# A change to a kernel

A Trainium2 kernel in raw Bass for eight cores. Each change is traced through the code before it is run; then its result is given, and at the end why.

## The inputs

From the reference program:

~~~python
D_MODEL = 1024
BATCH = 4
SEQ = 8192
DEPTH = 1
CHUNK = 64
MIX_WIDTH = D_MODEL
CONV_WIDTH = MIX_WIDTH // 2
CONV_GROUPS = 8
CONV_K = 3
GMLP_WIDTH = MIX_WIDTH - CONV_WIDTH
GMLP_HEADS = 8
GMLP_HEAD_DIM = GMLP_WIDTH // GMLP_HEADS
GMLP_BLOCK = 128
D_FF = 4 * D_MODEL
IN_PROJ = 3 * CONV_WIDTH + 2 * GMLP_WIDTH
EPS = 1e-6
kernel_name = "hybrid_conv_gmlp_parallel_block"
def setup_inputs(seed: int = 0) -> dict:
    key = jax.random.key(seed)
    ks = jax.random.split(key, 16)
    f32 = jnp.float32
    nrm = lambda k, shape, scale: (jax.random.normal(k, shape, f32) * scale)
    return {
        "x": jax.random.normal(ks[0], (BATCH, SEQ, D_MODEL), f32),
        "norm1_g": 1.0 + nrm(ks[1], (DEPTH, D_MODEL), 0.02),
        "w_in": nrm(ks[2], (DEPTH, D_MODEL, IN_PROJ), D_MODEL ** -0.5),
        "conv_w": nrm(ks[3], (DEPTH, CONV_WIDTH, CONV_K), CONV_K ** -0.5),
        "gmlp_ln_g": 1.0 + nrm(ks[4], (DEPTH, GMLP_WIDTH), 0.02),
        "gmlp_ln_b": nrm(ks[5], (DEPTH, GMLP_WIDTH), 0.02),
        "gmlp_ws": nrm(ks[6], (DEPTH, GMLP_HEADS, GMLP_BLOCK, GMLP_BLOCK), GMLP_BLOCK ** -0.5),
        "gmlp_bs": 1.0 + nrm(ks[7], (DEPTH, GMLP_HEADS, GMLP_BLOCK), 0.02),
        "out_norm_conv_g": 1.0 + nrm(ks[8], (DEPTH, CONV_WIDTH), 0.02),
        "out_norm_gmlp_g": 1.0 + nrm(ks[9], (DEPTH, GMLP_WIDTH), 0.02),
        "w_out": nrm(ks[10], (DEPTH, MIX_WIDTH, D_MODEL), MIX_WIDTH ** -0.5),
        "norm2_g": 1.0 + nrm(ks[11], (DEPTH, D_MODEL), 0.02),
        "w_up": nrm(ks[12], (DEPTH, D_MODEL, D_FF), D_MODEL ** -0.5),
        "w_down": nrm(ks[13], (DEPTH, D_FF, D_MODEL), D_FF ** -0.5),
        "final_g": 1.0 + nrm(ks[14], (D_MODEL,), 0.02),
    }
~~~

## The kernel

This version passes the check below. Parts that the changes do not touch are left out, as marked.

~~~python
import contextlib
import random
import numpy as np
import concourse.bass as bass
import concourse.mybir as mybir
from concourse.bass_utils import run_bass_kernel_spmd
F32 = mybir.dt.float32
BF16 = mybir.dt.bfloat16
F16 = mybir.dt.float16
ALU = mybir.AluOpType
AF = mybir.ActivationFunctionType
NCORES = 8
D = 1024
SEQ = 8192
BATCH = 4
TOK = SEQ * BATCH // NCORES
MT = 512
NMT = TOK // MT
NGRP = NMT // 2
# ... lines 20 to 22 left out
KB = 1024
ENGS = ("pe", "act", "dve", "pool", "sp")
DMA_FIRST, DMA_LAT = 2.3, {"sp": 2.0, "act": 2.0, "pool": 3.5}
class Op:
    __slots__ = ("eng", "fn", "dma_key", "deps", "needs_inc", "sem", "semval", "waits", "idx", "occ", "dur",
# ... lines 28 to 32 left out
        self.ops, self.left, self.phys = [], 0, None
# ... lines 34 to 36 left out
    def keys(self):
        return [("ps", id(self))]
class Late:
    def __init__(self, bank, fn):
        self.bank, self.fn = bank, fn
    def rearrange(self, *a, **k):
        return Late(self.bank, lambda t: self.fn(t).rearrange(*a, **k))
    def ap(self):
        return self.fn(self.bank.phys)
def real(x):
    return x.ap() if isinstance(x, Late) else x
class Queues:
    def __init__(self, rate=310e3):
        self.rate, self.t, self.work = rate, DMA_FIRST, {"sp": [], "pool": []}
    def drain(self, work, until):
        t, end = self.t, {"sp": self.t, "pool": self.t}
        a, b = work["sp"], work["pool"]
        while (a or b) and t < until:
            heads = [q[0] for q in (a, b) if q]
            total = sum(h[1] for h in heads)
            step = min(min(h[0] / h[1] for h in heads) * total / self.rate, until - t)
# ... lines 58 to 65 left out
    def issue(self, eng, t, nbytes, weight):
# ... lines 67 to 69 left out
        self.work[eng].append([float(nbytes), weight])
        return self.drain({q: [list(x) for x in w] for q, w in self.work.items()}, 1e9)[eng] + DMA_LAT[eng]
class Sched:
    def __init__(self):
# ... lines 74 to 81 stand in the diff
        op.occ = occ
        op.dur = occ + 0.09 if dur is None else dur
        op.key, op.fixed = op.idx if key is None else key, key is not None
        op.banks = banks
        op.opens = None
        for b in banks:
            if not b.ops:
                op.opens = b
            b.ops.append(op)
            b.left += 1
# ... lines 92 to 116 stand in the diff
        draws = [{op: rnd.choice((0.0, 0.0, 1.0)) * rnd.uniform(1.0, 6.0) for op in dmas} for _ in range(6)]
        best = None
        for t in range(tries + 1):
# ... lines 120 to 141 left out
        for o, deps in best[2]:
# ... lines 143 to 147 left out
    def replay(self, order, late, lat=0.12):
        t_free = {e: 0.0 for e in ENGS}
        queues, cold, end = Queues(), 3.4, 0.0
        for o in order:
# ... lines 152 to 155 left out
            occ = o.occ
# ... lines 157 to 209 left out
    def place(self, ops, phys, lat=0.12):
# ... lines 211 to 282 left out
    def resolve(self):
        keys = []
        for op in self.ops:
            op.waits = [d for d in op.deps if not (d.eng == "pe" and op.eng == "pe")]
# ... lines 287 to 304 left out
    def emit(self, eng, e):
        waited = {}
        for op in self.by_eng[eng]:
            best = {}
            for d in op.waits:
                k = id(d.sem)
                if d.semval > best.get(k, (None, 0))[1]:
                    best[k] = (d.sem, d.semval)
            for k, (sem, val) in best.items():
                if waited.get(k, 0) >= val:
# ... lines 315 to 322 left out
class Arena:
    def __init__(self, nc, base):
        self.nc, self.base = nc, base
    def buf(self, name, off, shape, dt):
        esz = 4 if dt == F32 else 2
        n = int(np.prod(shape))
        t = self.nc.alloc_sbuf_tensor_at(name, [128] + list(shape), dt, offset=self.base + off)
        return Buf(t, off, n * esz // shape[0])
# ... lines 331 to 335 left out
    def keys(self, i=0, n=1):
        a = self.off + i * self.stride
        b = self.off + (i + n) * self.stride
        return [("sb", p) for p in range(a // KB, (b + KB - 1) // KB)]
def build_program():
    nc = bass.Bass("TRN2", target_bir_lowering=False)
# ... lines 342 to 348 stand in the diff
    wst_d = din("wst", [128, 8, 128])
    wv_d = din("wv", [128, 8, 512])
    wcxb_d = din("wcxb", [4, 128, 8 * 3 * 128])
    wu_d = din("wu", [128, 8, 512])
# ... lines 353 to 362 stand in the diff
        ar = Arena(nc, base)
        PS = [es.enter_context(nc.psum_tensor(f"PS{i}", [128, MT], F32)) for i in range(8)]
        PRM = ar.buf("PRM", 0, [NPRM], F32)
        ONESD = ar.buf("ONESD", 256, [128], BF16)
        ONESE = ar.buf("ONESE", 512, [128], BF16)
        ONE1 = ar.buf("ONE1", 768, [64], F16)
        SMALL = ar.buf("SMALL", 1 * KB, [64], F32)
        BIAS = ar.buf("BIAS", 2 * KB, [4, 128], F32)
# ... lines 371 to 405 stand in the diff
        CH = YB[:, 2, 0:4 * HW].rearrange("p (c j) -> p c j", c=4)
        ZH = YB[:, 3, 0:4 * HW].rearrange("p (c j) -> p c j", c=4)
        HQ = [ar.buf("HQ0", (o + 68) * KB, [8, HW], BF16), ar.buf("HQ1", (o + 69) * KB, [8, HW], F16)]
# ... lines 409 to 412 left out
        G1, G2, GF, GCONV, GGM, GLN, BLN, CW = 0, 8, 16, 24, 28, 32, 36, 40
        CONST, ONES = [("const",)], [("const0",)]
        def pcol(b, k):
            return PRM[:, b + k:b + k + 1]
        rot = {}
        def nxt(name, n):
            v = rot.get(name, 0)
            rot[name] = (v + 1) % n
            return v
        banks = []
        def bank8():
            return Bank(banks)
        def pe(bank, mms, reads):
            def fn(e):
                ins = None
                for (o_, l, r, st, sp) in mms:
                    ins = e.matmul(real(o_), lhsT=l, rhs=r, start=st, stop=sp, skip_group_check=True)
                return ins
            occ = sum(max(r.shape[-1], 64) for (_o, _l, r, _s, _p) in mms) / 2370.0
            S.add("pe", fn, reads=reads, writes=bank.keys(), occ=occ, dur=occ + 0.2, banks=[bank])
        def act(out, in_, func, reads, writes, n=MT, **kw):
            aps = sum(1 for v in kw.values() if not isinstance(v, (int, float)))
            S.add("act", lambda e: e.activation(out=out, in_=real(in_), func=func, **kw), reads=reads, writes=writes,
                  occ=(n / 1.2 + 100 + 70 * aps) / 1000, dur=(n / 1.2 + 290 + 70 * aps) / 1000,
                  banks=[in_.bank] if isinstance(in_, Late) else [])
        def dve(fn, reads, writes, n=MT, rate=1, src=None):
            S.add("dve", fn, reads=reads, writes=writes, occ=(n / rate + 90) / 960,
                  dur=(n / rate + 237) / 960, banks=[src.bank] if isinstance(src, Late) else [])
        def tt(out, in0, in1, op, reads, writes, n=MT, rate=1):
            dve(lambda e: e.tensor_tensor(out=out, in0=real(in0), in1=in1, op=op), reads, writes, n, rate, in0)
        def stt(out, in0, scalar, in1, op0, op1, reads, writes, n=MT):
            dve(lambda e: e.scalar_tensor_tensor(out=out, in0=real(in0), scalar=scalar, in1=in1, op0=op0, op1=op1),
                reads, writes, n + 53, 1, in0)
        def scale(ap, col, keys, n):
            dve(lambda e: e.tensor_scalar(out=ap, in0=ap, scalar1=col, scalar2=None, op0=ALU.mult), keys + CONST,
                keys, n, 4)
        def dma(eng, out, in_, reads, writes, dkey, nbytes, key=None, margin=0.5, packet=1.0):
            S.add(eng, lambda e: e.dma_start(out=out, in_=in_), reads=reads, writes=writes, dma_key=dkey,
                  nbytes=nbytes, occ=0.6 if eng == "sp" else 1.0, key=key, margin=margin, packet=packet)
        def rstd(out_ap, bank, n, writes, in_ap=None, reads=None):
            act(out_ap, bank[:, 0:n] if in_ap is None else in_ap, AF.Ln,
                (bank.keys() if reads is None else reads) + ONES, writes, n=n, bias=EPST, scale=1.0)
            act(out_ap, out_ap, AF.Exp, writes, writes, n=n, scale=-0.5)
        def halve(q, n):
            h = n // 2
            tt(q[:, 0:h, :], q[:, 0:h, :], q[:, h:n, :], ALU.add, q.keys(0, n), q.keys(0, h), n=h * MT, rate=2)
# ... lines 459 to 465 stand in the diff
            while n > rows:
                halve(q, n)
# ... lines 468 to 502 stand in the diff
            pe(bank, [(bank[:, 0:HW], ONESD[:, :], SQH[:, k, :], k == 0, k == 7) for k in range(8)],
               HQ[0].keys() + ONES)
            rstd(RSH, bank, HW, YB.keys(1))
            tt(HH, XH, RSH.unsqueeze(1).broadcast_to([128, 8, HW]), ALU.mult, YB.keys(0, 2), HQ[1].keys(), n=8 * HW)
# ... lines 507 to 513 left out
        def stage_v(m):
# ... lines 515 to 527 left out
            for t in range(4):
                act(VH[:, t, :], banks[t][:, :], AF.Identity, banks[t].keys() + [("lnr",)], VH.keys(t),
                    scale=LNR[:, t:t + 1])
# ... lines 531 to 537 stand in the diff
                              for k in range(k0, k0 + nk)], h.keys(k0, nk) + w.keys(k0, nk))
            act(Z[:, c, 128:640], bC[:, :], AF.Identity, bC.keys(), Z.keys(c))
            tt(Z[:, c, 128:640], bX[:, :], Z[:, c, 128:640], ALU.mult, bX.keys() + Z.keys(c), Z.keys(c))
            act(YA[:, c, :], Z[:, c, 128:640], AF.Identity, Z.keys(c) + CONST, YA.keys(c), scale=pcol(CW, 3 * c + 2))
            for i in (1, 0):
                stt(YA[:, c, :], Z[:, c, 126 + i:638 + i], pcol(CW, 3 * c + i), YA[:, c, :], ALU.mult, ALU.add,
# ... lines 544 to 550 stand in the diff
            pe(bS, [(bS[64 * hh:64 * hh + 64, t * 128:(t + 1) * 128],
                     VH[:, t, (2 * c + hh) * 64:(2 * c + hh + 1) * 64], WST[:, 2 * c + hh, :], True, True)
# ... lines 553 to 555 left out
            bias_b = BIAS[:, c, :].unsqueeze(1).broadcast_to([128, 4, 128])
            stt(YB[:, c, :].rearrange("p (t i) -> p t i", t=4), bS[:, :].rearrange("p (t i) -> p t i", t=4),
# ... lines 558 to 564 stand in the diff
                tt(YN[:, quad, :, :], src[:, :, ts], rs[:, ts].unsqueeze(1).broadcast_to([128, 4, MT // 2]), ALU.mult,
# ... lines 566 to 591 stand in the diff
               p.keys(0) + p.keys(3, 2), p.keys(3) + p.keys(5), n=8 * n, rate=2)
            tt(p[:, 6, :, :], p[:, 1, :, :], p[:, 5, :, :], ALU.add, p.keys(1) + p.keys(5), p.keys(6), n=4 * n, rate=2)
        def combine(p, dst, src, dkeys, reads, margin):
            i, lkey, skey = dkeys
            dma("pool", p[:, 0:4, :, :], src[i % 16].rearrange("p (a k n) -> p a k n", a=4, k=4), reads,
# ... lines 597 to 634 stand in the diff
            h2_sums()
        def h2_sums():
            tsum(lambda i, j, d: H2[:, i:j:d, :, :], h2k, 4 * MT)
        def h2k(q, k=None):
            a = H2.off + q * 4 * KB
# ... lines 640 to 656 stand in the diff
                          for k in range(4)], h2k(b) + w.keys(a))
            A, C, Dk = bA.keys(), bC.keys(), bD.keys()
            sn = SN[nxt("sn", 3)]
            def add(i, bank):
                tt(sn[:, i, :], bank[:, :], sn[:, i, :], ALU.add, bank.keys() + sn.keys(i), sn.keys(i))
# ... lines 662 to 677 left out
            prod(bA, P4, False, True)
            act(SN4[:, :], bA[:, :], AF.Relu, A, SN4.keys())
            act(A2[:, q, 4, :], SN4[:, :], AF.Square, SN4.keys(), a2k(q, 4))
# ... lines 681 to 689 stand in the diff
            add(0, d1, bD)
            prod(bC, P5, True, False)
            add(1, d2, bC)
            prod(bA, P6, False, False)
            add(1, d1, bA)
            prod(bC, P3, False, True)
            add(1, d1, bC)
            prod(bA, P7, False, False)
# ... lines 698 to 754 stand in the diff
            landed = [("landed",) + name]
            dma("pool", dst, src, gate[-3], keys + landed, ("w",) + name, nbytes, key=first(),
                packet=1.7)
            gate.append(landed)
        def consts(e):
# ... lines 760 to 762 left out
            return e.memset(EPST, EPS)
        S.add("dve", consts, writes=[("const0",)], occ=0.6)
# ... lines 765 to 772 stand in the diff
        wcxb = [wcxb_d[c].rearrange("p (k j n) -> p k j n", k=8, j=3) for c in range(4)]
        def load_c(c):
# ... lines 775 to 797 left out
        after = gate[-3]
        for i, (dst, src) in enumerate(((WSF[0], wst_d[:, 0:4, :]), (WSF[1], wst_d[:, 4:8, :]), (BSF, bsf_d))):
# ... lines 800 to 803 left out
        for i, kk, mm in ((0, 0, 0), (1, 1, 0), (2, 1, 1), (3, 0, 1)):
            wload(WO[:, i, :, :], wo_d[kk].rearrange("p (k n) -> p k n", k=4)[:, :, MT * mm:MT * (mm + 1)], WO.keys(i),
                  ("o", i), 1024 * KB)
            for k in range(4):
# ... lines 808 to 815 stand in the diff
        def bias():
            for h in range(2):
# ... lines 818 to 821 left out
            pe(bank, [(bank[64 * hh:64 * hh + 64, c * 128:(c + 1) * 128], ONE1[:, :], WST[:, 2 * c + hh, :], True, True)
                      for c in range(4) for hh in range(2)], WST.keys(0, 8) + CONST)
            tt(BIAS[:, :, :], bank[:, :].rearrange("p (c i) -> p c i", c=4),
               PRM[:, BLN:BLN + 4].unsqueeze(2).broadcast_to([128, 4, 128]), ALU.mult, bank.keys() + CONST, [("BIAS",)])
# ... lines 826 to 832 stand in the diff
        def refill(n):
            for _ in range(n):
                if pos["n"] < len(plan):
                    slots.append(load_w(pos["n"]))
                    pos["n"] += 1
        def up(q):
            (s,) = use(1)
            up_unit(q, s)
            refill(1)
# ... lines 842 to 848 stand in the diff
            last = m + 1 == NMT
# ... lines 850 to 856 stand in the diff
                        bias()
                stage_conv(m, c)
# ... lines 859 to 867 stand in the diff
            for c in range(4):
                stage_su(m, c)
# ... lines 870 to 884 left out
            out_proj(m)
            if not last:
# ... lines 887 to 914 stand in the diff
        dma_sems = {k: es.enter_context(nc.semaphore("dma_" + "_".join(str(x) for x in k))) for k in dma_keys}
        S.assign(eng_sems, dma_sems)
        block = es.enter_context(nc.Block())
        @block.tensor
        def _(e):
            S.emit("pe", e)
        @block.scalar
        def _(e):
            S.emit("act", e)
        @block.vector
        def _(e):
            S.emit("dve", e)
        @block.gpsimd
        def _(e):
            S.emit("pool", e)
        @block.sync
        def _(e):
            S.emit("sp", e)
            for k in dma_sems:
                if k[0] == "os":
                    e.wait_ge(dma_sems[k], S.final_dma[k])
    return nc
_CACHE = {}
def _host_inputs(inp):
# ... lines 939 to 952 left out
    bs = f(inp["gmlp_bs"][0])
    bsf = np.repeat(bs.reshape(4, 2, 1, 128), 64, axis=2).reshape(4, 128, 128).transpose(1, 0, 2)
    wst = f(inp["gmlp_ws"][0]).transpose(2, 0, 1)
# ... lines 956 to 969 stand in the diff
        "wu": f(w_in[:, :, 3].reshape(8, 128, 512).transpose(1, 0, 2)),
        "wcxb": f(w_in[:, :, [1, 2, 0]].transpose(3, 1, 0, 2, 4).reshape(4, 128, 3072)),
        "wo": f(w_out.transpose(0, 2, 1, 3).reshape(2, 128, 4096)),
# ... lines 973 to 976 left out
    for c in range(NCORES):
        b, half = c // 2, c % 2
        t0 = half * TOK
        xc = x[b, t0:t0 + TOK, :]
        xh = np.zeros((HW, D), np.float32)
# ... lines 982 to 988 stand in the diff
def kernel(**inputs):
    if "nc" not in _CACHE:
        _CACHE["nc"] = build_program()
    nc = _CACHE["nc"]
    maps = _host_inputs(inputs)
    res = run_bass_kernel_spmd(nc, maps, core_ids=list(range(NCORES)))
# ... lines 995 to 1000 stand in the diff
~~~

## The check

Each version is built for the chip and then run in the instruction-level simulator with its race detector on. The run must end, and the outputs must be finite and agree with the reference within bounds. A version can fail by a data race, a semaphore race, a deadlock, NaN or inf, wrong values, a read of memory that it has not written, or a refusal by the build. The simulator fills memory that was never written with NaN and refuses most reads of bytes that still belong to an earlier tile. The race detector takes semaphore waits and drains, with what follows from them, as order. Queue order serves between TensorE's matmuls and transposes, except in the row-tile case below; on another engine it does not order a compute instruction's write after an earlier compute instruction's read, whatever the distance. It also counts as data races, when nothing orders them, two engines on one PSUM bank and 32-partition quadrant, reads included; two matmuls from different row tiles of one tiling mode into one bank and quadrant; and two Pool instructions in which different Q7 cores both read or both write the same 16 partitions, the cores being counted from each operand's start partition. A wait on an engine's compute instruction covers its earlier compute instructions. Most reads of SBUF or PSUM bytes last written under another tensor's name are refused, padding included.

## Change 1, to the kernel above

~~~diff
--- before.py
+++ after.py
@@ -74,8 +74,9 @@
         self.ops = []
         self.last_w = {}
         self.readers = {}
+        self.groups = {}
     def add(self, eng, fn, reads=(), writes=(), occ=0.1, dur=None, dma_key=None, nbytes=0, key=None, banks=(), margin=0.0,
-            packet=1.0):
+            packet=1.0, group=None):
         op = Op()
         op.margin, op.packet = margin, packet
         op.eng, op.fn, op.dma_key, op.idx, op.nbytes = eng, fn, dma_key, len(self.ops), nbytes
@@ -92,25 +93,26 @@
         op.deps, op.needs_inc, op.sem, op.semval, op.waits = [], False, None, None, []
         deps = {}
         for k in reads:
-            w = self.last_w.get(k)
-            if w is not None:
+            for w in self.last_w.get(k, ()):
                 deps[id(w)] = w
         for k in writes:
-            w = self.last_w.get(k)
-            if w is not None:
+            joins = group is not None and self.groups.get(k, (None, None))[0] == group
+            for w in self.groups[k][1] if joins else list(self.last_w.get(k, ())) + self.readers.get(k, []):
                 deps[id(w)] = w
-            for r in self.readers.get(k, ()):
-                deps[id(r)] = r
         for k in reads:
             self.readers.setdefault(k, []).append(op)
         for k in writes:
-            self.last_w[k] = op
+            if group is not None and self.groups.get(k, (None, None))[0] == group:
+                self.last_w[k].append(op)
+                continue
+            self.groups[k] = (group, list(self.last_w.get(k, ())) + self.readers.get(k, []))
+            self.last_w[k] = [op]
             self.readers[k] = []
         deps.pop(id(op), None)
         op.deps = list(deps.values())
         self.ops.append(op)
         return op
-    def schedule(self, phys, rounds=8, tries=120):
+    def schedule(self, phys, rounds=8, tries=20):
         base = [(op, op.deps) for op in self.ops]
         rnd = random.Random(1)
         dmas = [op for op, _ in base if op.dma_key is not None]
@@ -342,7 +344,9 @@
     S = Sched()
     def din(name, shape):
         return nc.dram_tensor(name, shape, F32, kind="ExternalInput").ap()
-    xT = din("xT", [NMT, 128, 8 * MT])
+    xN = din("xN", [NMT, 4, 128, 1024])
+    xT0 = din("xT0", [128, 8 * MT])
+    gfr_d = din("gfr", [128, 1024])
     xh = din("xh", [128, 8, HW])
     prm_d = din("prm", [128, NPRM])
     bsf_d = din("bsf", [128, 4, 128])
@@ -353,10 +357,11 @@
     wo_d = din("wo", [2, 128, 4 * 1024])
     wup_d = din("wup", [16, 128, 2048])
     wdn_d = din("wdn", [16, 128, 2048])
-    oT = nc.dram_tensor("oT", [NMT, 128, 8 * MT], F32, kind="ExternalOutput").ap()
-    x1_d = nc.dram_tensor("x1_s", [NMT, 128, 8 * MT], F32, kind="Internal").ap()
-    rs_d = nc.dram_tensor("rs_s", [NMT, 128, MT], F32, kind="Internal").ap()
-    ws_d = nc.dram_tensor("ws_s", [32, 128, 3584], F16, kind="Internal").ap()
+    oN = nc.dram_tensor("oN", [NMT, 4, 128, 1024], F32, kind="ExternalOutput").ap()
+    x1_d = nc.dram_tensor("x1_s", [NMT, 4, 128, 1024], F32, kind="Internal").ap()
+    h2_d = nc.dram_tensor("h2_s", [NMT, MT, 1024], F16, kind="Internal").ap()
+    wsu_d = nc.dram_tensor("wsu_s", [16, 128, 3584], F16, kind="Internal").ap()
+    wsd_d = nc.dram_tensor("wsd_s", [2, 7, 128, 8, 512], F16, kind="Internal").ap()
     es = contextlib.ExitStack()
     with es:
         base = (nc.sbuf_base + 1023) // 1024 * 1024
@@ -371,35 +376,35 @@
         WST = ar.buf("WST", 4 * KB, [8, 128], F16)
         EPST = SMALL[:, 0:1]
         LNS, LNR, WMEAN = SMALL[:, 4:8], SMALL[:, 8:12], SMALL[:, 16:24]
+        SSX, SS1, SSF = SMALL[:, 36:40], SMALL[:, 40:44], SMALL[:, 48:56]
         o = 6
         WV = ar.buf("WV", o * KB, [8, 512], F16)
         WCXB = [ar.buf(f"WCXB{c}", (o + 8 + 6 * c) * KB, [8, 3, 128], F16) for c in range(4)]
         WU = ar.buf("WU", (o + 32) * KB, [8, 512], F16)
         DUMP = [ar.buf(f"DUMP{i}", (o + 40 + i) * KB, [MT], BF16) for i in range(2)]
+        DUMPW = ar.buf("DUMPW", (o + 40) * KB, [2, MT], BF16)
         Z = ar.buf("Z", (o + 42) * KB, [4, 640], F32)
         YA = ar.buf("YA", (o + 52) * KB, [4, MT], F32)
         YB = ar.buf("YB", (o + 60) * KB, [4, MT], F32)
         SQ = [ar.buf(f"SQ{i}", (o + a) * KB, [4, MT], BF16) for i, a in enumerate((78, 68))]
         YN = ar.buf("YN", (o + 68) * KB, [7, 4, MT // 2], F16)
-        X1Q = ar.buf("X1Q", (o + 70) * KB, [8, MT], BF16)
         HT = [ar.buf("HT0", (o + 126) * KB, [8, MT], F16), ar.buf("HT1", (o + 82) * KB, [8, MT], F16)]
-        XQ = [ar.buf("XQ0", (o + 126) * KB, [8, MT], BF16), ar.buf("XQ1", (o + 82) * KB, [8, MT], BF16)]
-        PREP = [ar.buf(f"PREP{i}", (o + 90 + 7 * i) * KB, [7, 4, 128], F16) for i in range(2)]
-        RS1 = [ar.buf(f"RS1{i}", (o + 104 + 2 * i) * KB, [MT], F32) for i in range(3)]
+        XQ = ar.buf("XQ", (o + 126) * KB, [8, MT], BF16)
+        PREP = [ar.buf(f"PREP{i}", (o + a) * KB, [7, 4, 128], F16) for i, a in enumerate((90, 97, 192))]
+        RS1 = [ar.buf(f"RS1{i}", (o + 104 + 2 * i) * KB, [MT], F32) for i in range(2)]
+        HTK = [ar.buf(f"HTK{i}", (o + a) * KB, [2, MT], F16) for i, a in enumerate((108, 198))]
         X = [ar.buf(f"X{i}", (o + a) * KB, [8, MT], F32) for i, a in enumerate((134, 110, 150))]
         WO = ar.buf("WO", (o + 166) * KB, [7, 4, MT], F16)
-        RS7 = ar.buf("RS7", (o + 194) * KB, [MT], F32)
         VH = ar.buf("VH", (o + 194) * KB, [4, MT], F16)
-        RING = [ar.buf(f"RING{i}", (o + 7 * i) * KB, [7, 4, 128], F16) for i in range(6)]
-        A2 = ar.buf("A2", (o + 42) * KB, [8, 7, MT], BF16)
-        SN = [ar.buf(f"SN{i}", (o + a) * KB, [3, MT], F32) for i, a in enumerate((98, 104, 182))]
+        RU = [ar.buf(f"RU{i}", (o + 8 * i) * KB, [7, 4, 128], F16) for i in range(6)]
+        RD = [ar.buf(f"RD{i}", (o + 8 * i) * KB, [8, 512], F16) for i in range(6)]
+        A2 = ar.buf("A2", (o + 48) * KB, [8, 7, MT], BF16)
+        SN = [ar.buf(f"SN{i}", (o + a) * KB, [3, MT], F32) for i, a in enumerate((104, 142, 182))]
         SN4 = ar.buf("SN4", (o + 110) * KB, [MT], F32)
-        XS = [ar.buf(f"XS{i}", (o + 142 + 4 * i) * KB, [2, MT], F32) for i in range(2)]
+        DUMPF = ar.buf("DUMPF", (o + 112) * KB, [2, MT], BF16)
         H2 = ar.buf("H2", (o + 114) * KB, [7, 4, MT], F16)
         R = [ar.buf("RA", (o + 150) * KB, [8, MT], F32), ar.buf("RB", (o + 166) * KB, [8, MT], F32)]
-        RS2 = [ar.buf(f"RS2{i}", (o + 190 + 2 * i) * KB, [MT], F32) for i in range(3)]
-        RSL = [ar.buf(f"RSL{i}", (o + 198 - 2 * i) * KB, [MT], F32) for i in range(2)]
-        FSQ = [ar.buf(f"FSQ{i}", (o + a) * KB, [2, MT], BF16) for i, a in enumerate((188, 112, 142, 144))]
+        GFR = ar.buf("GFR", (o + 188) * KB, [2, MT], F32)
         assert base + (o + 200) * KB <= nc.sbuf_top
         XH = YB[:, 0, 0:8 * HW].rearrange("p (k j) -> p k j", k=8)
         RSH = YB[:, 1, 0:HW]
@@ -459,7 +464,7 @@
         def warm(reads, n):
             bank = bank8()
             pe(bank, [(bank[:, 0:128], ONESD[:, :], ONESD[:, :], True, True)] * n, ONES + reads)
-        def stats(src, q, n, ones, rows=2, first=False, behind=[]):
+        def stats(src, q, n, ones, rows=2, first=False):
             bank = bank8()
             for j in range(0, n, 2):
                 act(q[:, j:j + 2, :], src[:, j:j + 2, :], AF.Square, src.keys(j, 2), q.keys(j, 2), n=2 * MT)
@@ -468,35 +473,64 @@
                 n //= 2
             for i in range(0, n, 2):
                 pe(bank, [(bank[:, :], ones[:, :], q[:, j, :], j == 0, j == n - 1) for j in (i, i + 1)],
-                   q.keys(i, 2) + ONES + behind)
+                   q.keys(i, 2) + ONES)
                 if first:
                     warm(q.keys(i, 2), 8 if i + 2 < n else 52)
             return bank
         def first(n=[-1000]):
             n[0] += 1
             return n[0]
-        def load_x(m, chain=None, js=range(4)):
+        def load_x(m, chain=None):
             b = X[(m + 1) % 3]
-            for j in js:
-                src = xT[m, :, 2 * MT * j:2 * MT * (j + 1)].rearrange("p (k t) -> p k t", k=2)
+            for j in range(4):
                 after = [] if chain is None else chain[-3]
                 landed = [("landed", "x", m, j)]
-                dma("sp" if m < 3 else "pool", b[:, 2 * j:2 * j + 2, :], src, after, b.keys(2 * j, 2) + landed,
+                dma("sp" if m < 3 else "pool", rows(b, j), xN[m, j], after, b.keys(2 * j, 2) + landed,
                     ("xl", m < 3, (m + 1) % 3, j),
                     4 * 128 * 2 * MT, key=first() if m < 3 else None, margin=0.5 if m < 2 else 4.0)
                 if chain is not None:
                     chain.append(landed)
-        def stage0_stats(m, behind=[]):
-            return stats(X[(m + 1) % 3], XQ[m % 2], 8, ONESD, 8 if m < 2 else 2, m == 0, behind)
+        def load_first(js):
+            for j in js:
+                src = xT0[:, 2 * MT * j:2 * MT * (j + 1)].rearrange("p (k t) -> p k t", k=2)
+                dma("sp", X[1][:, 2 * j:2 * j + 2, :], src, [], X[1].keys(2 * j, 2), ("xf", j), 4 * 128 * 2 * MT,
+                    key=first())
+        def rows(b, s):
+            return b[:, 2 * s:2 * s + 2, :].rearrange("p a n -> p (a n)")
+        def turn(out, in_, reads, writes, dkey, nbytes, group=None, margin=1.0):
+            S.add("sp", lambda e: e.dma_start_transpose(out=out, in_=in_), reads=reads, writes=writes, dma_key=dkey,
+                  nbytes=nbytes, occ=0.6, margin=margin, packet=1.0, group=group)
+        def squares(b, s, dump, acc, key):
+            act(dump[:, :, :], b[:, 2 * s:2 * s + 2, :], AF.Square, b.keys(2 * s, 2), dump.keys(0, 2) + [key],
+                n=2 * MT + 170, accum_out=acc)
+        def rstd_rows(ap, n, reads, writes):
+            act(ap, ap, AF.Ln, reads + ONES, writes, n=n, bias=EPST, scale=1.0 / D)
+            act(ap, ap, AF.Exp, writes, writes, n=n, scale=-0.5)
+        def normed_rows(b, s, col, reads):
+            i = nxt("htk", 2)
+            act(HTK[i][:, :, :], b[:, 2 * s:2 * s + 2, :], AF.Identity, b.keys(2 * s, 2) + reads, HTK[i].keys(0, 2),
+                n=2 * MT, scale=col)
+            return i, HTK[i][:, :, :].rearrange("p a n -> p (a n)"), HTK[i].keys(0, 2)
+        def x_stats(m):
+            b = X[(m + 1) % 3]
+            for s in range(4):
+                squares(b, s, DUMPW, SSX[:, s:s + 1], ("ssx", s))
+            keys = [("ssx", s) for s in range(4)]
+            rstd_rows(SSX, 4, keys, keys)
+        def x_norm(m):
+            b, h = X[(m + 1) % 3], HT[m % 2]
+            for s in range(4):
+                i, ap, keys = normed_rows(b, s, SSX[:, s:s + 1], [("ssx", s)])
+                turn(h[:, :, 128 * s:128 * s + 128], ap, keys, h.keys(0, 8), ("xt", i), 2 * 128 * 1024, group=("ht", m))
         def normalize(out, src, rs, k0, n):
-            tt(out[:, k0:k0 + n, :], src[:, k0:k0 + n, :] if src is not out else out[:, k0:k0 + n, :],
+            tt(out[:, k0:k0 + n, :], src[:, k0:k0 + n, :],
                rs[:, :].unsqueeze(1).broadcast_to([128, n, MT]), ALU.mult, src.keys(k0, n) + rs.keys(),
                out.keys(k0, n), n=n * MT)
-        def stage0_norm(m, bank, step=4):
-            rs = RS1[nxt("rs", 3)]
+        def first_norm(bank):
+            rs = RS1[nxt("rs", 2)]
             rstd(rs[:, :], bank, MT, rs.keys())
-            for k in range(0, 8, step):
-                normalize(HT[m % 2], X[(m + 1) % 3], rs, k, step)
+            for k in range(0, 8, 2):
+                normalize(HT[0], X[1], rs, k, 2)
         def halo():
             act(SQH, XH, AF.Square, YB.keys(0), HQ[0].keys(), n=256)
             bank = bank8()
@@ -531,7 +565,7 @@
         def stage_conv(m, c):
             h, w = HT[m % 2], WCXB[c]
             bC, bX, bB = bank8(), bank8(), bank8()
-            nk = 2 if m < 2 else 4
+            nk = 2 if m < 1 else 4
             for k0 in range(0, 8, nk):
                 for j, bank in enumerate((bC, bX, bB)):
                     pe(bank, [(bank[:, :], w[:, k, j, :], h[:, k, :], k == 0, k == 7)
@@ -544,7 +578,6 @@
                     Z.keys(c) + YA.keys(c) + CONST, YA.keys(c))
             tt(YA[:, c, :], bB[:, :], YA[:, c, :], ALU.mult, bB.keys() + YA.keys(c), YA.keys(c))
             act(Z[:, c, 126:128], Z[:, c, 638:640], AF.Identity, Z.keys(c), Z.keys(c), n=2)
-            return bC.keys() + bX.keys() + bB.keys()
         def stage_su(m, c):
             h = HT[m % 2]
             bS, bU = bank8(), bank8()
@@ -558,7 +591,7 @@
                 pcol(GLN, c), bias_b, ALU.mult, ALU.add, bS.keys() + [("BIAS",)] + CONST, YB.keys(c))
             tt(YB[:, c, :], bU[:, :], YB[:, c, :], ALU.mult, bU.keys() + YB.keys(c), YB.keys(c))
         def y_norm(src, q, quads):
-            rs = RS1[nxt("rs", 3)]
+            rs = RS1[nxt("rs", 2)]
             rstd(rs[:, :], stats(src, q, 4, ONESE), MT, rs.keys())
             for i, quad in enumerate(quads):
                 ts = slice(i * MT // 2, (i + 1) * MT // 2)
@@ -566,26 +599,27 @@
                    src.keys(0, 4) + rs.keys(), YN.keys(quad), n=2 * MT)
         def out_proj(m):
             x = X[(m + 1) % 3]
-            half = MT // 2
-            for dc in (0, 2):
+            for u in range(2):
                 def prod(bank, p, first, last):
                     a, b = p
-                    pe(bank, [(bank[:, half * u:half * (u + 1)], WO[:, a, k, (dc + u) * 128:(dc + u + 1) * 128],
-                               YN[:, b, k, :], first and u == 0 and k == 0, last and k == 3)
-                              for u in range(2) for k in range(4)],
+                    pe(bank, [(bank[:, :], YN[:, b, k, 128 * u:128 * u + 128], WO[:, a, k, :], first and k == 0,
+                               last and k == 3) for k in range(4)],
                        YN.keys(b) + WO.keys(a))
                 def add(h, d_, bank):
-                    v = x[:, d_:d_ + 2, half * h:half * (h + 1)]
-                    tt(v, bank[:, :].rearrange("p (u t) -> p u t", u=2), v, ALU.add,
-                       bank.keys() + x.keys(d_, 2), x.keys(d_, 2))
-                winograd(prod, add, dc)
-                for j in (dc // 2, dc // 2 + 2):
-                    dst = x1_d[m, :, 2 * MT * j:2 * MT * (j + 1)].rearrange("p (k t) -> p k t", k=2)
-                    dma("sp", dst, x[:, 2 * j:2 * j + 2, :], x.keys(2 * j, 2), [("x1", m, j)], ("xs", (m + 1) % 3, j),
+                    j = 2 * (2 * h + u) + d_
+                    tt(x[:, j, :], bank[:, :], x[:, j, :], ALU.add, bank.keys() + x.keys(j), x.keys(j))
+                winograd(prod, add, 0, 1)
+                for h in range(2):
+                    s = 2 * h + u
+                    squares(x, s, DUMPW if m + 1 < NMT else DUMPF, SS1[:, 2 * u + h:2 * u + h + 1], ("ss1", u, h))
+                    dma("sp", x1_d[m, s], rows(x, s), x.keys(2 * s, 2), [("x1", m, s)], ("xs", (m + 1) % 3, s),
                         4 * 128 * 2 * MT)
-            rs = RS1[nxt("rs", 3)] if m + 1 < NMT else RS7
-            rstd(rs[:, :], stats(x, X1Q, 8, ONESD), MT, rs.keys())
-            dma("sp", rs_d[m], rs[:, :], rs.keys(), [("rsd", m)], ("rss", m % 2), 4 * 128 * MT)
+                keys = [("ss1", u, h) for h in range(2)]
+                rstd_rows(SS1[:, 2 * u:2 * u + 2], 2, keys, keys)
+                for h in range(2):
+                    s = 2 * h + u
+                    i, ap, hk = normed_rows(x, s, SS1[:, 2 * u + h:2 * u + h + 1], [("ss1", u, h)])
+                    dma("sp", h2_d[m, 128 * s:128 * s + 128, :], ap, hk, [("h2d", m, s)], ("hs", i), 2 * 128 * 1024)
         def wsum(p, n):
             tt(p[:, 4, :, :], p[:, 3, :, :], p[:, 2, :, :], ALU.add, p.keys(2, 2), p.keys(4), n=4 * n, rate=2)
             tt(p[:, 3:6:2, :, :], p[:, 0:1, :, :].broadcast_to([128, 2, 4, n]), p[:, 3:5, :, :], ALU.subtract,
@@ -597,38 +631,40 @@
                 p.keys(0, 4), lkey, 4 * 128 * 2048, margin=margin, packet=1.7)
             wsum(p, 128)
             dma("sp", dst, p[:, :, :, :], p.keys(0, 7), [("ws", i)], skey, 2 * 128 * 3584, packet=1.4)
-        def ws(i):
-            return ws_d[i].rearrange("p (a k n) -> p a k n", a=7, k=4)
         def prep(i, n):
-            combine(PREP[n % 2], ws(i), wup_d if i < 16 else wdn_d, (i, ("pl", n % 2), ("ps", n % 2)), WO.keys(3) if n < 2 else [], 5.0)
+            b = PREP[n]
+            if i < 16:
+                dst, src = wsu_d[i].rearrange("p (a k n) -> p a k n", a=7, k=4), wup_d
+            else:
+                dst = wsd_d[(i - 16) // 8, :, :, i % 8, :].rearrange("a p (k n) -> p a k n", k=4)
+                src = wdn_d
+            combine(b, dst, src, (i, ("pl", n), ("ps", n)), WO.keys(3) if i < 2 else [], 5.0)
         P1, P2, P3, P4, P5, P6, P7 = (0, 3), (1, 4), (6, 1), (2, 6), (4, 2), (5, 5), (3, 0)
-        RG = len(RING)
-        def wslot():
-            return nxt("ring", RG)
+        RG = len(RU)
+        ORDER = (P1, P2, P5, P6, P3, P7, P4)
         def load_w(n):
-            s, i = wslot(), plan[n]
-            if n < 32 and i >= 24:
-                combine(RING[s], ws(i), wdn_d, (i, ("fl", s), ("fs", s)), [], 5.0)
+            s, kind = nxt("ring", RG), plan[n]
+            if kind[0] == "u":
+                b = RU[s]
+                dma("sp", b[:, :, :, :], wsu_d[kind[1]].rearrange("p (a k n) -> p a k n", a=7, k=4), [("ws", kind[1])],
+                    b.keys(0, 7), ("wl", s), 2 * 128 * 3584, margin=3.0, packet=1.4)
             else:
-                dma("sp", RING[s][:, :, :, :], ws(i), [("ws", i)], RING[s].keys(0, 7), ("wl", s), 2 * 128 * 3584,
-                    margin=3.0, packet=1.4)
+                b = RD[s]
+                dma("sp", b[:, :, :], wsd_d[kind[1], kind[2]], [("ws", 16 + 8 * kind[1] + q) for q in range(8)],
+                    b.keys(0, 8), ("wl", s), 2 * 128 * 4096, margin=3.0, packet=1.4)
             return s
         def tsum(v, kf, n, done=[]):
             tt(v(0, 3, 2), v(1, 3, 1), v(2, 4, 1), ALU.subtract, kf(1) + kf(2) + kf(3), kf(0) + kf(2), n=2 * n, rate=2)
             tt(v(5, 6, 1), v(2, 3, 1), v(1, 2, 1), ALU.subtract, kf(1) + kf(2), kf(5), n=n, rate=2)
             tt(v(6, 7, 1), v(4, 5, 1), v(5, 6, 1), ALU.add, kf(4) + kf(5), kf(6) + done, n=n, rate=2)
         def h2_part(g, h):
-            m, rs = 2 * g + h, RSL[h]
-            dma("pool", rs[:, :], rs_d[m], [("rsd", m)], rs.keys(), ("rsl", h), 4 * 128 * MT, margin=4.0)
-            for j in range(4):
-                xs = XS[nxt("xs", 2)]
-                src = x1_d[m, :, 2 * MT * j:2 * MT * (j + 1)].rearrange("p (k t) -> p k t", k=2)
-                dma("pool", xs[:, :, :], src, [("x1", m, j)], xs.keys(0, 2), ("xsl", rot["xs"]), 4 * 128 * 2 * MT,
-                    margin=4.0)
-                for k in (2 * j, 2 * j + 1):
-                    q = ((3, 2), (4, 1))[k // 4][h]
-                    stt(H2[:, q, k % 4, :], xs[:, k % 2, :], pcol(G2, k), rs[:, :], ALU.mult, ALU.mult,
-                        xs.keys(k % 2) + rs.keys() + CONST, h2k(q, k % 4))
+            m = 2 * g + h
+            for kk in range(2):
+                q = ((3, 2), (4, 1))[kk][h]
+                turn(H2[:, q, :, :], h2_d[m, :, 512 * kk:512 * kk + 512], [("h2d", m, s) for s in range(4)], h2k(q),
+                     ("h2t", q), 2 * 512 * 512, margin=4.0)
+                for k in range(4):
+                    scale(H2[:, q, k, :], pcol(G2, 4 * kk + k), h2k(q, k), MT)
         def h2_stage(g):
             h2_part(g, 0)
             h2_part(g, 1)
@@ -640,17 +676,16 @@
             return [("sb", p) for p in (range(a // KB, a // KB + 4) if k is None else [a // KB + k])]
         def a2k(q, j):
             return [("sb", (A2.off + (q * 7 + j) * KB) // KB)]
-        def load_r(g, o_, pace=[]):
+        def load_r(g, s, pace=[]):
             for h in range(2):
                 m = 2 * g + h
-                dma("pool", R[h][:, o_::4, :], x1_d[m].rearrange("p (k t) -> p k t", k=8)[:, o_::4, :],
-                    [("x1", m, o_ // 2), ("x1", m, 2 + o_ // 2)] + pace, R[h].keys(o_) + R[h].keys(o_ + 4), ("rl", h, o_),
+                dma("pool", rows(R[h], s), x1_d[m, s], [("x1", m, s)] + pace, R[h].keys(2 * s, 2), ("rl", h, s),
                     4 * 128 * 2 * MT, margin=4.0)
         def banks_acd():
             return bank8(), bank8(), bank8()
         def up_unit(q, s):
             bA, bC, bD = banks_acd()
-            w = RING[s]
+            w = RU[s]
             def prod(bank, p, first, last):
                 a, b = p
                 pe(bank, [(bank[:, :], w[:, a, k, :], H2[:, b, k, :], first and k == 0, last and k == 3)
@@ -681,9 +716,8 @@
             stt(A2[:, q, 1:3, :], sn[:, 0:2, :], 0.0, sn[:, 0:2, :], ALU.max, ALU.mult, sn.keys(0, 2),
                 a2k(q, 1) + a2k(q, 2), n=2 * MT)
             tsum(lambda i, j, d: A2[:, q, i:j:d, :], lambda j: a2k(q, j), MT, [("up", q)])
-        def winograd(prod, add, d1):
+        def winograd(prod, add, d1, d2):
             bA, bC, bD = banks_acd()
-            d2 = d1 + 4
             prod(bA, P1, True, False)
             add(0, d1, bA)
             prod(bD, P2, True, True)
@@ -698,57 +732,48 @@
             add(1, d2, bA)
             prod(bA, P4, False, True)
             add(0, d2, bA)
-        def down_unit(o_, s0, s1):
-            def prod(bank, p, first, last):
+        def down(finish):
+            chains = [{P1: bA, P6: bA, P7: bA, P4: bA, P2: bD, P5: bC, P3: bC}
+                      for bA, bC, bD in (banks_acd() for _ in range(4))]
+            adds = {P1: (0, 0), P2: (0, 0), P5: (1, 1), P6: (1, 0), P3: (1, 0), P7: (1, 1), P4: (0, 1)}
+            def step(p, w, s):
                 a, b = p
-                for hf, s in enumerate((s0, s1)):
-                    w = RING[s]
-                    pe(bank, [(bank[:, :], w[:, a, k, :], A2[:, 4 * hf + k, b, :], first and hf == 0 and k == 0,
-                               last and hf == 1 and k == 3) for k in range(4)],
-                       [x for k in range(4) for x in a2k(4 * hf + k, b)] + w.keys(a))
-            def addr(h, d_, bank):
-                tt(R[h][:, d_, :], bank[:, :], R[h][:, d_, :], ALU.add, bank.keys() + R[h].keys(d_),
-                   R[h].keys(d_))
-            winograd(prod, addr, o_)
-        def final(g):
-            rss = []
-            for h in range(2):
-                b, rs = R[h], RS2[nxt("rs", 3)]
-                rss.append(rs)
-                sq = FSQ if g < NGRP - 1 or h == 0 else FSQ[2:]
-                bank = bank8()
-                for j in range(4):
-                    f = sq[min(j, 1)]
-                    act(f[:, :, :], b[:, j::4, :], AF.Square, b.keys(j) + b.keys(j + 4), f.keys(0, 2), n=2 * MT)
-                    halve(f, 2)
-                    if j in (1, 2):
-                        tt(sq[0][:, 0, :], sq[0][:, 0, :], f[:, 0, :], ALU.add, sq[0].keys(0) + f.keys(0),
-                           sq[0].keys(0), rate=2)
-                    if j >= 2:
-                        f = sq[j - 2]
-                        pe(bank, [(bank[:, :], ONESD[:, :], f[:, 0, :], j == 2, j == 3)], f.keys(0) + CONST)
-                    if g == NGRP - 1:
-                        for k in (j, j + 4):
-                            act(b[:, k, :], b[:, k, :], AF.Identity, b.keys(k) + CONST, b.keys(k), scale=pcol(GF, k))
-                rstd(rs[:, :], bank, MT, rs.keys())
-            def piece(j, after):
-                for h in range(2):
-                    b, rs, m = R[h], rss[h], 2 * g + h
-                    bk = b.keys(j) + b.keys(j + 4)
-                    if g == NGRP - 1:
-                        tt(b[:, j::4, :], b[:, j::4, :], rs[:, :].unsqueeze(1).broadcast_to([128, 2, MT]), ALU.mult,
-                           bk + rs.keys(), bk, n=2 * MT)
-                    else:
-                        for k in (j, j + 4):
-                            stt(b[:, k, :], b[:, k, :], pcol(GF, k), rs[:, :], ALU.mult, ALU.mult,
-                                b.keys(k) + rs.keys() + CONST + after, b.keys(k))
-                    dma("sp", oT[m].rearrange("p (k t) -> p k t", k=8)[:, j::4, :],
-                        b[:, j::4, :], bk, [("out", m, j)], ("os", h, j), 4 * 128 * 2 * MT)
-            return piece
-        load_x(0, js=range(2))
+                bank = chains[s][p]
+                pe(bank, [(bank[:, :], A2[:, q, b, 128 * s:128 * s + 128], w[:, q, :], p in (P1, P2, P5) and q == 0,
+                           p in (P2, P3, P4) and q == 7) for q in range(8)],
+                   [x for q in range(8) for x in a2k(q, b)] + w.keys(0, 8))
+                h, d_ = adds[p]
+                b, j = R[h], 2 * s + d_
+                tt(b[:, j, :], bank[:, :], b[:, j, :], ALU.add, bank.keys() + b.keys(j), b.keys(j))
+            together = 7 if finish is None else 3
+            for p in ORDER[:together]:
+                w = RD[use(1)[0]]
+                for s in range(4):
+                    step(p, w, s)
+                refill(1)
+            if finish is not None:
+                ws = [RD[i] for i in use(4)]
+                for s in range(4):
+                    for p, w in zip(ORDER[3:], ws):
+                        step(p, w, s)
+                    finish(s)
+        def gains(g, s):
+            for h in (1, 0):
+                squares(R[h], s, DUMPF, SSF[:, 2 * s + h:2 * s + h + 1], ("ssf", s, h))
+                rstd_rows(SSF[:, 2 * s + h:2 * s + h + 1], 1, [("ssf", s, h)], [("ssf", s, h)])
+        def piece(g, s, after):
+            for h in (1, 0):
+                b = R[h]
+                for d_ in range(2):
+                    j = 2 * s + d_
+                    stt(b[:, j, :], b[:, j, :], SSF[:, 2 * s + h:2 * s + h + 1], GFR[:, d_, :], ALU.mult, ALU.mult,
+                        b.keys(j) + GFR.keys(d_) + [("ssf", s, h)] + after, b.keys(j))
+                dma("sp", oN[2 * g + h, s], rows(b, s), b.keys(2 * s, 2), [("out", 2 * g + h, s)], ("os", h, s),
+                    4 * 128 * 2 * MT)
+        load_first(range(2))
         dma("sp", XH, xh, [], YB.keys(0), ("misc", 4), 128 * KB, key=first())
         dma("sp", PRM[:, :], prm_d, [], [("prm",)], ("misc", 0), 4 * 128 * NPRM, key=first())
-        load_x(0, js=range(2, 4))
+        load_first(range(2, 4))
         x0 = X[1]
         gate = [x0.keys(2), x0.keys(4), x0.keys(6)]
         def wload(dst, src, keys, name, nbytes):
@@ -765,8 +790,7 @@
         dve(lambda e: e.tensor_copy(out=SMALL[:, 32:33], in_=EPST), [("const0",), ("prm",)], CONST, n=1)
         act(SMALL[:, 33:34], EPST, AF.Square, [("const0",)], [("table",)], n=1)
         halo()
-        b0 = stage0_stats(0)
-        stage0_norm(0, b0, 2)
+        first_norm(stats(X[1], XQ, 8, ONESD, 8, True))
         def gain(row, w, ks, col, n):
             for k in ks:
                 scale(row(k), pcol(col, k), w.keys(k), n)
@@ -808,8 +832,9 @@
                 scale(WO[:, i, k, :], pcol(GCONV, 4 * kk + k), WO.keys(i), MT)
         wsum(WO, MT)
         load_x(2, gate)
+        load_x(0, gate)
         halo_c(0)
-        first_banks = stage_conv(0, 0)
+        stage_conv(0, 0)
         halo_c(1)
         stage_conv(0, 1)
         stage_v(0)
@@ -826,7 +851,7 @@
             tt(BIAS[:, :, :], BIAS[:, :, :], BSF, ALU.add, [("BIAS",)] + WSB[2].keys(), [("BIAS",)])
         slots = []
         plan = [i for g in range(NGRP) for p in range(2) for i in
-                [8 * p + q for q in range(8)] + [16 + 8 * p + q for q in range(8)]]
+                [("u", 8 * p + q) for q in range(8)] + [("d", p, q[0]) for q in ORDER]]
         pos = {"n": 0}
         def use(n):
             return [slots.pop(0) for _ in range(n)]
@@ -842,7 +867,7 @@
         def prep_some(m):
             if m >= 1 and pos["prep"] < 24:
                 n = pos["prep"]
-                prep(n, n)
+                prep(n, n % 2)
                 pos["prep"] += 1
         pos["prep"] = 0
         for m in range(NMT):
@@ -850,7 +875,7 @@
             for c in range(1, 4):
                 if m == 0:
                     if c == 1:
-                        b0 = stage0_stats(1, first_banks)
+                        x_stats(1)
                         continue
                     halo_c(c)
                     if c == 2:
@@ -859,9 +884,9 @@
                 if c == 1:
                     prep_some(m)
                 if c == 1 and not last:
-                    b0 = stage0_stats(m + 1)
+                    x_stats(m + 1)
             if not last:
-                stage0_norm(m + 1, b0, 2 if m == 0 else 4)
+                x_norm(m + 1)
             y_norm(YA, SQ[0], (3, 2))
             if last:
                 refill(4)
@@ -887,28 +912,35 @@
                 stage_conv(m + 1, 0)
             if m + 3 < NMT:
                 load_x(m + 3)
-        piece = None
+        dma("pool", GFR[:, :, :].rearrange("p a n -> p (a n)"), gfr_d, [], GFR.keys(0, 2), ("gf",), 4 * 128 * 1024)
+        done = None
         for g in range(NGRP):
             for p in range(2):
                 for q in range(2 if g == 0 and p == 0 else 0, 8):
                     up(q)
+                    if g == 0 and p == 0:
+                        prep(22 + q, 2)
                     if p == 0 and q % 2:
-                        if piece is not None:
-                            piece(q // 2, [("up", (1, 3, 5, 7)[q // 2])])
+                        if done is not None:
+                            piece(g - 1, q // 2, [("up", (1, 3, 5, 7)[q // 2])])
                         if g > 0:
                             load_r(g, q // 2)
                         else:
-                            for o_ in ((0, 1), (2,), (3,))[q // 2 - 1]:
-                                load_r(g, o_, [("up", q - 2)])
+                            for s_ in ((0, 1), (2,), (3,))[q // 2 - 1]:
+                                load_r(g, s_, [("up", q - 2)])
+                if g == 0 and p == 0:
+                    prep(30, 2)
+                    prep(31, 2)
                 if p == 1 and g + 1 < NGRP:
                     h2_stage(g + 1)
-                for o_ in range(4):
-                    sa, sb_ = use(2)
-                    down_unit(o_, sa, sb_)
-                    refill(2)
-            piece = final(g)
-        for j in range(4):
-            piece(j, [])
+                def finish(s):
+                    gains(NGRP - 1, s)
+                    piece(NGRP - 1, s, [])
+                down(finish if g == NGRP - 1 and p == 1 else None)
+            done = g
+            if g < NGRP - 1:
+                for s in range(4):
+                    gains(g, s)
         S.schedule(PS)
         dma_keys = S.resolve()
         eng_sems = {e_: es.enter_context(nc.semaphore(f"sem_{e_}")) for e_ in ENGS}
@@ -956,14 +988,15 @@
     w_in = f(inp["w_in"][0]).reshape(8, 128, 5, 4, 128)
     w_out = f(inp["w_out"][0]).reshape(2, 4, 128, 1024)
     w_up = f(inp["w_up"][0]).reshape(2, 4, 128, 2, 2, 8, 128)
-    w_dn = f(inp["w_down"][0]).reshape(2, 2, 2, 4, 128, 2, 4, 128)
+    w_dn = f(inp["w_down"][0]).reshape(2, 2, 8, 128, 2, 512)
     quads = [(0, 0), (0, 1), (1, 1), (1, 0)]
     wup = np.stack([w_up[kk, :, :, :, i] for i, kk in quads])
     wup = wup.transpose(3, 4, 2, 0, 1, 5)
-    wdn = np.stack([w_dn[:, kk, :, :, :, i] for i, kk in quads])
-    wdn = wdn.transpose(1, 5, 2, 4, 0, 3, 6)
+    wdn = np.stack([w_dn[:, kk, :, :, i] for i, kk in quads])
+    wdn = wdn.transpose(1, 2, 3, 0, 4)
     shared = {
         "prm": np.ascontiguousarray(prm),
+        "gfr": np.ascontiguousarray(np.broadcast_to(f(inp["final_g"]).reshape(1, D), (128, D))),
         "bsf": np.ascontiguousarray(bsf),
         "wst": np.ascontiguousarray(wst),
         "wv": f(w_in[:, :, 4].reshape(8, 128, 512).transpose(1, 0, 2)),
@@ -982,7 +1015,8 @@
         if half == 1:
             xh[HW - 2:HW] = x[b, t0 - 2:t0, :]
         m = dict(shared)
-        m["xT"] = np.ascontiguousarray(xc.reshape(NMT, MT, 8, 128).transpose(0, 3, 2, 1)).reshape(NMT, 128, 8 * MT)
+        m["xN"] = np.ascontiguousarray(xc.reshape(NMT, 4, 128, D))
+        m["xT0"] = np.ascontiguousarray(xc[0:MT].reshape(MT, 8, 128).transpose(2, 1, 0)).reshape(128, 8 * MT)
         m["xh"] = np.ascontiguousarray(xh.T.reshape(8, 128, HW).transpose(1, 0, 2))
         maps.append(m)
     return maps
@@ -995,6 +1029,5 @@
     out = np.empty((BATCH, SEQ, D), np.float32)
     for c in range(NCORES):
         b, half = c // 2, c % 2
-        o = np.asarray(res.results[c]["oT"]).reshape(NMT, 128, 8, MT)
-        out[b, half * TOK:(half + 1) * TOK, :] = o.transpose(0, 3, 2, 1).reshape(TOK, D)
+        out[b, half * TOK:(half + 1) * TOK, :] = np.asarray(res.results[c]["oN"]).reshape(TOK, D)
     return out
~~~

### Trace

1. The diff in order.
 - `Sched.add`: `last_w` becomes a list, and `groups` lets writes with one tag skip ordering among themselves. `tries` drops to 20.
 - DRAM: `xN`, `xT0`, `gfr`, `oN`, token-major `x1_s`, `h2_s` (fp16), `wsu_s`, `wsd_s`.
 - SBUF: new `SSX`/`SS1`/`SSF` columns, `DUMPW`, one `XQ`, third `PREP`, `HTK`, `RU`/`RD` on one ring, moved `A2` and `SN`, `DUMPF`, `GFR`.
 - `load_first`, `turn`, `x_stats`, `x_norm`, `first_norm` replace stage 0.
 - `out_proj` is token-major and writes `h2_d`. `combine` and `prep` write two stores.
 - `h2_part` transposes from DRAM. `down` keeps four chains open. `gains` and `piece` replace `final`.
 - Host layouts and the output copy follow.

2. Grouped writes. Do the four transposes of one `("ht", m)` lose an ordering? The first sets `self.groups[k] = (group, list(last_w) + readers)` and `last_w[k] = [op]`. The next three take `self.groups[k][1]`, the old writers and readers, and append to `last_w`. A matmul on `h` then takes all four as dependencies, and the next writer takes all four plus the readers. The tag has m in it, so m=4 on `HT[0]` does not join m=2. Columns `128*s:128*s+128` are disjoint bytes. Order is complete.

3. Semaphores of the transposes: `("xt", i)` with i = 0,1,0,1. Can s=0 and s=2 be in flight on one semaphore? The transpose s=2 reads `HTK[0]`, which `normed_rows` rewrites on ScalarE. That write follows the reader s=0, so it waits for its full count, and s=2 waits for that write. `resolve` drops only PE-to-PE waits. `("hs", i)` is serialized by the same buffer, `("h2t", q)` by `h2k(q)`. No increment is ambiguous.

4. Legality of the transposes. fp16, destination SBUF, partitions 128, issued from SP. The Trainium skill's DMA page wants 2-byte data, HWDGE, a multiple of 16 partitions, and forbids two transposing streams together. Every `turn` goes on "sp", so there is one stream. For s=0 input [128,1024] goes to [128,8,128], `out[p,k,t] = in[t,128k+p]`; for H2, [512,512] goes to [128,4,512]. Counts match: 131072 and 262144. Whether the builder takes a three-dimensional output is not printed; nothing shown contradicts it.

5. First tile. `xT0` is `transpose(2, 1, 0)`, so [128,8,512], matching `load_first`. `first_norm` reads X[1] and writes HT[0] over XQ, pages 126 to 133, after the stats matmuls read XQ. `load_x(0, gate)` rewrites X[1] token-major: its writes wait for those readers, and `out_proj(0)` reads it later. Was the `[1]` slot otherwise still feature-major? It is reloaded before use, so no.

6. Statistics columns: SSX 36:40, SS1 40:44, SSF 48:56 in a 64-column SMALL, clear of 32 and 33. `accum_out` writes each before Ln reads it, `scale=1.0 / D` gives the mean, and each key orders the next tile's rewrite after `normed_rows` or `piece` reads. SS1 index 2u+h is consistent in all three places.

7. SBUF overlaps (KB over o).
 - HTK0 108-110 after RS1 104-108; SN0 104-110 later.
 - HTK1 198-200; PREP2 192-199; VH 194-198; WO 166-194; GFR 188-192; SN2 182-188.
 - A2 48-104 (56 KB), ring 0-48, DUMPF 112-114, H2 114-142, SN1 142-148, R 150-182.
 PREP2 shares page 198 with HTK1. Is a stale name read? Preps into PREP2 begin after the m loop; HTK1 is last read in `out_proj(7)` at the latest, and page keys order the DMA behind that read. DUMPF shares X[1] pages, last used by m=6; keys cover it. The end is still 200 KB under the unchanged assert.

8. `out_proj`. For u=0, h=1: tokens 256 to 383, s=2, j=4+d_. `lhsT` is [128,128], `rhs` WO [128,512], output one whole bank. Old destinations dc and dc+4 become output halves 0 and 1; quads (3,2) are token halves as before. `first and k == 0` clears a bank only at a chain's start. x is stored under `("x1", m, s)` and h2 under `("h2d", m, s)`, the keys later readers name.

9. Down weights. Host: stack (4,2,8,128,512), `transpose(1,2,3,0,4)` gives 16 rows of [128,4,512], row 8p+q. `prep(i)` for i=16..31 writes `wsd_d[(i-16)//8, :, :, i%8, :]`, i.e. a, partition, 512. The `("d",p,a)` load names all eight `ws` keys. Are 24 to 31 emitted before the p=1 loads? `prep(22+q,2)` covers 24 to 29 for q=2..7, then 30 and 31, all before `down` of p=0. With a ring of six, d entries of p=1 start at plan index 23, loaded in the p=1 ups. Emitted in time.

10. `down` arithmetic. bA accumulates P1, P6, P7, P4; bC takes P5 then P3; bD P2. `adds`: P1,P2 to (0,0); P1+P6, P5+P3 to (1,0); P5 and P1+P6+P7 to (1,1); the last to (0,1). This equals the printed `winograd` sequence. ORDER's a values 0,1,4,5,6,3,2 are each p[0], matching `use(1)` order.

11. Banks. Twelve chains, eight banks: do they fit? After P1, four A are open; P2 adds four D, each free after its add; P5 takes four C. Peak is 8. Could early ups steal banks? u0 enters the ring only after P2's readers, with three banks at most, leaving one for C; chain s can then run P5, P6, P3 and free it. u1 needs P5 finished for every s. The allocator's lines are left out, but no cycle shows.

12. Tail. `piece` multiplies by SSF and GFR, whose load waits for WO's readers; `load_r(g, s)` follows `piece(g-1, s)` and waits for its store. In the last pass `use(4)` takes the four remaining weights, and `finish(s)` follows P4 of that s. Output `oN` reshapes to TOK by D directly.

13. Weighing. No step followed a suspicion to a failure. The riskiest access is the set of four grouped transposes into HT; `for w in self.last_w.get(k, ())` makes readers wait for every one. Residual doubt lies in the transposes' acceptance and in bank placement at eight of eight. The forecast is a pass.

Verdict before the run: it passes the check (chance of passing: 73 in 100).

### Result

The version passed the check.

## Why change 1 passed

A near version read memory that it had not written, or went out of bounds:

~~~text
RuntimeError: Attempt to read data for sbuf tensor RU5_85 (id: 48) accessed memory that's potentially conflicting with
  - DUMPW_58 (line 331, 
~~~

From that version to this one:

~~~diff
--- before.py
+++ after.py
@@ -612,5 +612,5 @@
                 for h in range(2):
                     s = 2 * h + u
-                    squares(x, s, DUMPW, SS1[:, 2 * u + h:2 * u + h + 1], ("ss1", u, h))
+                    squares(x, s, DUMPW if m + 1 < NMT else DUMPF, SS1[:, 2 * u + h:2 * u + h + 1], ("ss1", u, h))
                     dma("sp", x1_d[m, s], rows(x, s), x.keys(2 * s, 2), [("x1", m, s)], ("xs", (m + 1) % 3, s),
                         4 * 128 * 2 * MT)
~~~

The riskiest place was scratch in the last tile's `out_proj`. `DUMPW` lies at `(o + 40) * KB` and spans 2 KB. `RU5` starts at the same `8 * 5` = 40 KB and spans 7 KB. With `last` set, `refill(4)` loads four slots early, and the later loop starts at `q=2`, so `up(0)` and `up(1)`, each with `refill(1)`, were added earlier. That makes at least one load into each of slots 0 to 5. The two calls stand in left-out lines ahead of `out_proj(m)`: everything from that call to the `q=2` loop is printed and holds no `up`. So the load of `RU5` was added first, as the message implies.

Page keys only order the scratch write after that load. They cannot keep the weights, so the later unit reads bytes last written as `DUMPW`. The near version's message says this: a read of `RU5_85` met `DUMPW_58`.

`DUMPW if m + 1 < NMT else DUMPF` moves the last tile's writes to 112-114 KB. There `SN4` ends at 112, `H2` begins at 114, and `X[1]` was last used by m=6. The deciding rule, that most reads of bytes last written under another tensor's name are refused, comes from the check and the message.

The trace in hindsight. The forecast was right. Two clauses of step 7 are false, without effect on the verdict. The load into `PREP2` writes only `p.keys(0, 4)`, pages 192 to 195, so page 198 (quad 6) is ordered behind `HTK1`'s read through the add in `wsum`, not through that DMA. `SN0` is not only later than `HTK0`: `up(0)` takes it before `out_proj(7)` writes `HTK0`, and page keys order the two. Step 7 also came nearest to the fault: it set down "ring 0-48, DUMPF 112-114" and closed `DUMPF` against `X[1]`, but never set `DUMPW`, 40-42 KB, against `RU5`, 40-47 KB, so the reason for `DUMPF` in the last tile was not reached. Step 4 left the builder's acceptance of the three-dimensional transpose open, and step 11 left bank placement open with the allocator's lines left out; the pass settles both for the build and the simulator, nothing for the chip.

To carry over. When early weight loads overlap the last tile of an earlier phase, check each write-only scratch buffer of that tile against the ring slots already loaded. Dependency keys order an overwrite but do not preserve the data.
